# A change to a kernel

A Trainium2 kernel in raw Bass. Each change is traced through the code before it is run; then its result is given, and at the end why.

## The inputs

From the reference program:

~~~python
D_MODEL = 1024
BATCH = 1
SEQ = 256
DEPTH = 1
DEC_BATCH = 1
DEC_SEQ = 1024
PAST_LEN = 128
D_MIX = D_MODEL
CONV_W = D_MIX // 2
CONV_K = 3
N_HEADS = 4
V_DIM = (D_MIX // 2) // N_HEADS
QK_DIM = V_DIM // 2
QK_W = N_HEADS * QK_DIM
V_W = N_HEADS * V_DIM
N_GATES = 4
CHUNK = 128
N_EXPERTS = 16
EXPERT_FF = 1024
CAPACITY_FACTOR = 2
EPS = 1e-6
SPLITS = (CONV_W, 2 * CONV_W, 3 * CONV_W,
          3 * CONV_W + QK_W, 3 * CONV_W + 2 * QK_W,
          3 * CONV_W + 2 * QK_W + V_W, 3 * CONV_W + 2 * QK_W + 2 * V_W)
D_IN = 3 * CONV_W + 2 * QK_W + 2 * V_W + N_GATES * N_HEADS
kernel_name = "hybrid_conv_mlstm_ec_moe_encoder"
_drawn_inputs = setup_inputs
def setup_inputs(seed: int = 0) -> dict:
    key = jax.random.key(seed)
    ks = jax.random.split(key, 16)
    f32 = jnp.float32
    x_prompt = jax.random.normal(ks[0], (BATCH, SEQ, D_MODEL), f32)
    x_sample = jax.random.normal(ks[1], (DEC_BATCH, DEC_SEQ, D_MODEL), f32)
    norm1_g = 1.0 + 0.05 * jax.random.normal(ks[2], (DEPTH, D_MODEL), f32)
    w_in = jax.random.normal(ks[3], (DEPTH, D_MODEL, D_IN), f32) * D_MODEL ** -0.5
    conv_w = jax.random.normal(ks[4], (DEPTH, CONV_K, CONV_W), f32) * CONV_K ** -0.5
    i_bias = 0.1 * jax.random.normal(ks[5], (DEPTH, 2, N_HEADS), f32)
    f_bias = jnp.linspace(3.0, 6.0, N_HEADS, dtype=f32)[None, None, :] + \
        0.1 * jax.random.normal(ks[6], (DEPTH, 2, N_HEADS), f32)
    gate_bias = jnp.stack([i_bias[:, 0], f_bias[:, 0], i_bias[:, 1], f_bias[:, 1]], axis=1)
    head_norm_g = 1.0 + 0.05 * jax.random.normal(ks[7], (DEPTH, V_W), f32)
    w_out = jax.random.normal(ks[8], (DEPTH, D_MIX, D_MODEL), f32) * D_MIX ** -0.5
    norm2_g = 1.0 + 0.05 * jax.random.normal(ks[9], (DEPTH, D_MODEL), f32)
    w_router = jax.random.normal(ks[10], (DEPTH, D_MODEL, N_EXPERTS), f32) * D_MODEL ** -0.5
    w_gate = jax.random.normal(ks[11], (DEPTH, N_EXPERTS, D_MODEL, EXPERT_FF), f32) * D_MODEL ** -0.5
    w_up = jax.random.normal(ks[12], (DEPTH, N_EXPERTS, D_MODEL, EXPERT_FF), f32) * D_MODEL ** -0.5
    w_down = jax.random.normal(ks[13], (DEPTH, N_EXPERTS, EXPERT_FF, D_MODEL), f32) * EXPERT_FF ** -0.5
    final_g = 1.0 + 0.05 * jax.random.normal(ks[14], (D_MODEL,), f32)
    return {"x_prompt": x_prompt, "x_sample": x_sample, "norm1_g": norm1_g, "w_in": w_in,
            "conv_w": conv_w, "gate_bias": gate_bias, "head_norm_g": head_norm_g, "w_out": w_out,
            "norm2_g": norm2_g, "w_router": w_router, "w_gate": w_gate, "w_up": w_up,
            "w_down": w_down, "final_g": final_g}
def setup_inputs(seed=0):
    import zlib
    import numpy as np
    out = dict(_drawn_inputs(seed))
    spreads = {}
    factors = {'head_norm_g': 2.889, 'norm2_g': 3.206}
    for name, (base, spread) in spreads.items():
        noise = np.random.default_rng([zlib.crc32(name.encode()), seed]).standard_normal(out[name].shape)
        drawn = base * np.exp(spread * noise) if base else spread * noise
        out[name] = __import__('jax').numpy.asarray(drawn.astype(out[name].dtype))
    for name, factor in factors.items():
        out[name] = (out[name] * factor).astype(out[name].dtype)
    return out
~~~

## The kernel

This version passes the check below. Parts that the changes do not touch are left out, as marked.

~~~python
from contextlib import ExitStack
import concourse.bass as bass
from concourse import mybir
ALU = mybir.AluOpType
ACT = mybir.ActivationFunctionType
AX_X = mybir.AxisListType.X
F32 = mybir.dt.float32
F32R = mybir.dt.float32r
BF16 = mybir.dt.bfloat16
U32 = mybir.dt.uint32
P = 128
NEG = -1.0e30
# ... lines 13 to 22 left out
def hybrid_conv_mlstm_moe(nc, x_prompt, x_sample, norm1_g, w_in, conv_w, gate_bias, head_norm_g, w_out,
                          norm2_g, w_router, w_gate, w_up, w_down, final_g, y_prompt, y_sample):
    D = x_prompt.shape[2]
    SP_, SS_ = x_prompt.shape[1], x_sample.shape[1]
    T = SP_ + SS_
    KD = D // P
    NT = T // P
    NTP = SP_ // P
    CW = conv_w.shape[2]
    H = gate_bias.shape[2]
    DV = (D // 2) // H
# ... lines 34 to 39 left out
    CAPP, CAPS = 2 * SP_ // NE, 2 * SS_ // NE
# ... lines 41 to 46 left out
    assert (D, DV, DK, H, CAPS) == (1024, 128, 64, 4, 128) and SP_ % 256 == 0 and SS_ % 512 == 0
# ... lines 48 to 51 left out
    qk_d = nc.dram_tensor("qk_d", (4, P, T), F32).ap()
    v_d = nc.dram_tensor("v_d", (T, VW), F32).ap()
    o_d = nc.dram_tensor("o_d", (T, VW), F32).ap()
    conv_d = nc.dram_tensor("conv_d", (CW // P, P, T), F32).ap()
    negm_d = nc.dram_tensor("negm_d", (2 * H, T), F32).ap()
    inter_d = nc.dram_tensor("inter_d", (2 * H, T), F32).ap()
    decay_d = nc.dram_tensor("decay_d", (2 * H, NT), F32).ap()
    state_d = nc.dram_tensor("state_d", (NT, P, 2, 2 * VPAD), F32).ap()
    acc_d = nc.dram_tensor("acc_d", (T, D), F32).ap()
    tok_d = nc.dram_tensor("tok_d", (T, D), F32).ap()
    groups = [(0, SP_)] + [(SP_ + i * 512, 512) for i in range(SS_ // 512)]
# ... lines 63 to 72 left out
    NCH = len(chunks)
    pgroups = []
    for j, (kind, _, part) in enumerate(chunks):
# ... lines 76 to 98 left out
    staged = [i for i, g in enumerate(pgroups) if g[1] in ("k", "q", "v", "o", "gb")]
    stage_no = {i: s for s, i in enumerate(staged)}
    of_chunk = {j: [i for i, g in enumerate(pgroups) if g[0] == j] for j in range(NCH)}
# ... lines 102 to 109 left out
    with out:
# ... lines 111 to 114 left out
        psum = out.enter_context(nc.psum_tensor("psum", [P, 8, 512], F32))
# ... lines 116 to 120 left out
        def stage_buffers(specs, *inner):
            got = {}
            with ExitStack() as s:
                for n, shape, dt in specs:
# ... lines 125 to 130 left out
        def overlay(skip, *specs):
            return stage_buffers([("below_" + specs[0][0], [P, skip // 4], F32)] + list(specs))
        def size(specs):
            return sum((int(np_prod(shape[1:])) * (2 if dt == BF16 else 4) + 31) // 32 * 32 for _, shape, dt in specs)
# ... lines 135 to 139 left out
        HN = [("hn_hi", [P, KD, T], F32R), ("hn_nar", [P, KD, 2 * T], BF16)]
# ... lines 141 to 144 left out
                ("st1", [P, 4, NT], F32), ("eps1", [P, 1], F32)]
        GATES = [("graw", [P, KD, 4 * H], F32), ("GA", [P, T], F32), ("gates_rest", [P, 1880], F32)]
        STATES = [("kT1", [P, 2, 2, 2, P], F32), ("v1", [P, 2, 2, H, VPAD], F32), ("wk", [P, 2, H, DK], F32),
                  ("ST", [P, 2, 2, 2, VPAD], F32), ("dcb", [P, 2, 2, NT], F32)]
        TAPS = [("gcS", [P, 2, T], F32), ("CU", [P, 2, T + 4], F32)]
        CONV = [("CV", [P, 2, T], F32)]
        b = stage_buffers(HN + WEIGHTS + STAGE + KEPT + GATES,
                          [("xa", [P, NT, D], F32), ("sq1", [P, D], F32), ("GT", [P, NT, P], F32)],
                          [("R", [ROWS, 5, T], F32), ("LI", [ROWS, T], F32), ("LF", [ROWS, T], F32),
                           ("MM", [ROWS, T], F32), ("TM", [P, T], F32)],
                          STATES + TAPS + CONV)
        def narrow(kind, k, t0, w):
            off = kind * SP_ + t0 if t0 < SP_ else 2 * SP_ + kind * (T - SP_) + t0 - SP_
            return b["hn_nar"][:, k, off:off + w]
        LOW, HIGH, EVERY = 0, 1, slice(0, KD)
        whi, wnar = (b["whi0"], b["whi1"]), (b["wnar0"], b["wnar1"])
        at_weights = size(HN)
        at_stage = at_weights + size(WEIGHTS)
        at_gates = at_stage + size(STAGE) + size(KEPT)
        at_states = at_gates + size(GATES)
        at_taps = at_states + size(STATES)
        at_conv = at_taps + size(TAPS)
# ... lines 167 to 179 stand in the diff
        d.update(overlay(at_weights + 3 * SLOT + 2 * WIDE, ("xs", [P, 2, D], F32)))
        d.update(overlay(at_stage, ("x1", [P, 2, D], F32)))
        d.update(overlay(at_conv, ("tk", [P, 2, D], F32), ("g2b", [P, D], F32)))
        scan_small = [("negm", [P, 2, 2 * H, P], F32), ("SD", [P, 2 * H, P], F32), ("hgc", [P, H], F32),
                      ("g2c", [P, KD], F32), ("wr", [P, KD, NE], F32), ("sm", [P, 2, 16], F32),
                      ("ms", [P, 2, 3, H + 1], F32), ("nlm", [P, 2], F32)]
        scan_in = [("kTs", [P, 2, 2, P], F32), ("qz", [P, 2, H, P], F32), ("vs", [P, 2, H, VPAD], F32),
                   ("inter", [P, 2, 4, P], F32), ("sts", [P, 2, 2, 2, VPAD], F32)]
        scan_work = [("E", [P, 2, 2 * H, P], F32), ("qs", [P, 2 * H, P], F32), ("hb", [P, H, DV], F32),
                     ("ht", [P, H, DV], F32), ("mix", [P, H, DV], F32), ("junkh", [P, H, DV], F32)]
        assert size(scan_small) <= size(GATES) and size(scan_in) <= size(STATES) and size(scan_work) <= size(TAPS)
        d.update(overlay(at_gates, *scan_small))
        d.update(overlay(at_states, *scan_in))
        d.update(overlay(at_taps, *scan_work))
        d.update(overlay(size(HN[:1]), ("router", [P, KD, T], F32)))
        router = d["router"][:, 3, 0:SP_].rearrange("p (k e) -> p k e", k=KD)
        quarter_sums, expert_sum = d["router"][:, 2, 0:P], d["router"][:, 2, P:P + NE]
# ... lines 197 to 203 stand in the diff
        def out_raw(k):
            return d["woraw0"][:, k, :] if k < 4 else d["woraw4"][:, k, SP_:T]
        def out_hi(k):
# ... lines 207 to 214 stand in the diff
        GV = keep("GV", [SEL, P])
        GI = keep("GI", [SEL, P], U32)
        GIF = keep("GIF", [SEL, P])
        GV2 = keep("GV2", [NE, P])
        GI2 = keep("GI2", [NE, P])
        from_first = keep("from_first", [NE, P])
        GC = keep("GC", [P, NE, 2])
        IDX = keep("IDX", [P, NE, 2], U32)
        last_idx = keep("last_idx", [P, 1], U32)
        RAW, RING = 8, 6
        PIECE = KD * CH
        f = stage_buffers([
            ("eraw", [P, RAW, PIECE], F32), ("ehi", [P, RING, PIECE], F32R), ("elo", [P, RING, PIECE], BF16),
            ("xg", [P, D], F32), ("xgp", [P, CH], F32),
            ("xc1", [P, KD, 2, NC], F32R), ("xb", [P, 2, KD, NC], BF16),
            ("gu", [P, 2, 2, 2, NC], F32), ("sg", [P, 2, NC], F32), ("hid", [P, KF, NC], F32),
            ("hc", [P, KF, 2, CAPS], F32R), ("hbf", [P, KF, CAPS], BF16),
            ("yt", [P, D], F32), ("yp", [P, CH], F32),
            ("idx", [P, 2, 2], U32), ("gcol", [P, 2], F32)],
            [("xc0", [P, KD, 2, NC], F32R)],
            [("spare", [P, KD * 2 * NC], F32)])
        xc = (f["xc0"], f["xc1"])
        spare = f["spare"]
        same_token = spare[:, 2 * D:2 * D + P]
        fs = spare[:, 2 * D + P:2 * D + P + 4 * NT].rearrange("p (a n) -> p a n", a=4)
        fl = spare[:, 2 * D + 2 * P:2 * D + 2 * P + 10].rearrange("p (a n) -> p a n", a=5)
        eps = spare[:, 2 * D + 2 * P + 32:2 * D + 2 * P + 33]
        gains = colS[:, :, :].rearrange("p a c -> p (a c)")
        gf, gfq = gains[:, 0:D], gains[:, D:D + CH]
        FINAL = [0, 1, 8, 9, 2, 3, 4, 5, 6, 7]
        FINAL_BATCHES = [(0, 4), (4, NT)]
        def final_tile(n):
            if n < 8:
                return f["eraw"][:, n // 2, D * (n % 2):D * (n % 2) + D]
            return spare[:, D * (n - 8):D * (n - 8) + D]
        S = {n: sem("s_" + n) for n in (
            "bar act_ch dve_ch pool_ch "
            "x_in0 x_in1 x_in2 x_in3 x_in4 g1_in g1_small const zeroed small_in sumsq rooted xn_done xT_ps hn_hi hn_lo hn_nar "
            "w_in0 w_in1 gT_ps w_hid w_hi w_lo w_nar proj ev_act ev_dve st0 st1 st2 st3 "
# ... lines 254 to 260 stand in the diff
            "gu_ps gu_add sg_done hid_done hc_hi hc_lo hb_bf dn_ps y_done scat settled "
            "conv_done cvl_done aff_out g2b_in tk_scaled gf_in f_in0 f_in1 f_in2 f_in3 f_in4 f_sum f_root f_y f_out f_out_p f_gath f_same f_row f_sq f_quart f_done f_set").split()}
        x_in = (S["x_in0"], S["x_in1"], S["x_in2"], S["x_in3"], S["x_in4"])
        w_ind, stg = (S["w_in0"], S["w_in1"]), (S["st0"], S["st1"], S["st2"], S["st3"])
        l1, ld = (S["l1_0"], S["l1_1"]), (S["ld0"], S["ld1"])
        ldm = (S["ldm0"], S["ldm1"])
        ld_mix, ld_x = (S["ld_mix0"], S["ld_mix1"]), (S["ld_x0"], S["ld_x1"])
        wo_in, st_out = (S["wo_in0"], S["wo_in4"], S["wo_in5"], S["wo_in6"], S["wo_in7"]), (S["st_out0"], S["st_out1"])
        x1_out, tk_out = (S["x1_out0"], S["x1_out1"]), (S["tk_out0"], S["tk_out1"])
        er = (S["er0"], S["er1"], S["er2"], S["er3"], S["er4"], S["er5"], S["er6"], S["er7"])
        f_in = (S["f_in0"], S["f_in1"], S["f_in2"], S["f_in3"], S["f_in4"])
        def barrier(eng, k):
            eng.drain().then_inc(S["bar"], 1)
            eng.wait_ge(S["bar"], 5 * k)
        def arrive(eng):
            eng.drain().then_inc(S["bar"], 1)
        def rows_of(row):
            return row.partition_broadcast(P).rearrange("p a n -> p (a n)")
        seqs = [(0, NTP), (NTP, NT)]
        fwd = list(range(NT))
        bwd = [c for lo, hi in seqs for c in range(hi - 1, lo - 1, -1)]
        starts = [lo for lo, _ in seqs]
        def natural(ap2, lo, hi):
# ... lines 284 to 318 left out
        def _(sp):
# ... lines 320 to 397 left out
            def load_mix(n):
                s, t = n % 2, tokens_of(n)
                if n >= 2:
                    sp.wait_ge(S["mxl_done"], n - 1)
                sp.dma_start(og[:, s, :], o_d[t, :]).then_inc(ld_mix[s], 16)
                sp.dma_start(cvs[:, s, :, :], conv_d[:, :, t].rearrange("r p t -> p r t")).then_inc(ld_mix[s], 16)
            def load_x(n):
                if n >= 2:
                    sp.wait_ge(S["x1_done"], 2 * (n - 1))
# ... lines 407 to 411 left out
            with nc.allow_non_contiguous_dma(reason="router columns and norm weights by row"):
                sp.dma_start(d["wr"][:, :, :], w_router[0].rearrange("(k p) n -> p k n", p=P)).then_inc(S["cst_in"], 16)
                sp.dma_start(d["g2c"][:, :], norm2_g[0].rearrange("(k p) -> p k", p=P)).then_inc(S["cst_in"], 16)
                sp.dma_start(d["hgc"][:, :], head_norm_g[0].rearrange("(k p) -> p k", p=P)).then_inc(S["cst_in"], 16)
# ... lines 416 to 423 left out
            for k in range(4, KD):
                sp.dma_start(out_raw(k), w_out[0, k * P:(k + 1) * P, :]).then_inc(wo_in[k - 3], 16)
# ... lines 426 to 446 left out
            def load_weights(e, s, first=False):
                for j in range(NB):
                    if first and j == 0:
                        sp.wait_ge(S["o_ps"], 2 * NT)
# ... lines 451 to 481 left out
            for k, n in enumerate(FINAL):
# ... lines 483 to 485 left out
            for k, n in enumerate(FINAL):
# ... lines 487 to 490 left out
        def _(pool):
# ... lines 492 to 499 left out
            def tokens_narrow(n):
                pool.wait_ge(S["hn_hi"], n + 1)
                pool.tensor_copy(narrow(HIGH, EVERY, n * P, P), b["hn_hi"][:, :, n * P:(n + 1) * P].bitcast(F32)
# ... lines 503 to 519 left out
                pool.dma_start(dst, b["stage"][:, s, 0:w]).then_inc(stg[s], 16)
                if i == of_chunk[0][-1]:
                    clear_rows()
                if i == COLUMNS_AT - 1:
                    pool.wait_ge(S["rows_nat"], 1)
                    pool.wait_ge(S["rows_exp"], 9)
                    with nc.allow_non_contiguous_dma(reason="one decay a chunk"):
                        for dr in range(2):
                            rows, dst = slice(32 * dr, 32 * dr + H), slice(4 * dr, 4 * dr + 4)
                            pool.dma_start(negm_d[dst, :], b["R"][rows, 4, :]).then_inc(S["rows_out"], 16)
                            pool.dma_start(inter_d[dst, :], b["R"][rows, 3, :]).then_inc(S["rows_out"], 16)
                            last = (P - 1, 0)[dr]
                            pool.dma_start(decay_d[dst, :], b["R"][rows, 3, last::P][:, 0:NT]
                                           ).then_inc(S["rows_out"], 16)
            def store_state(i):
                pool.wait_ge(S["st_upd"], i + 1)
                for dr, c in ((0, fwd[i]), (1, bwd[i])):
                    pool.dma_start(state_d[c, :, dr, :], b["ST"][:, i % 2, dr, :, :].rearrange("p a n -> p (a n)")
                                   ).then_inc(st_out[i % 2], 16)
            def select_causal(n):
                pool.wait_ge(S["e_exp"], n + 1)
                for dr, sign in ((0, 1), (1, -1)):
                    e = d["E"][:, n % 2, H * dr:H * dr + H, :]
# ... lines 543 to 548 stand in the diff
                if n >= 1:
                    pool.wait_ge(S["num_ps"], n)
                for dr in range(2):
                    for half in range(2):
                        q = pool.tensor_tensor(d["qs"][:, H * dr + half:H * dr + H:2, :], d["qz"][:, s, half::2, :],
                                               d["inter"][:, s, 2 * dr:2 * dr + 2, :], ALU.mult)
                q.then_inc(S["qs_done"], 1)
            def late_tokens(m):
                if m == LATE:
                    pool.wait_ge(S["g2b_in"], 16)
                else:
                    pool.wait_ge(S["aff_done"], NT)
                pool.wait_ge(S["tk_scaled"], m - LATE + 1)
                pool.tensor_tensor(d["tk"][:, m % 2, :], d["tk"][:, m % 2, :], g2b, ALU.mult
                                   ).then_inc(S["tk_done"], 1)
                pool.wait_ge(S["tk_done"], m + 1)
                pool.dma_start(tok_d[tokens_of(m), :], d["tk"][:, m % 2, :]).then_inc(tk_out[m % 2], 16)
            in_last = of_chunk[NCH - 1]
            for n in range(3):
                tokens_narrow(n)
            for i in range(in_last[0]):
                if i == KEYS_AT[0]:
                    store_state(0)
                if i in STATE_AT:
                    store_state(STATE_AT.index(i) + 1)
                if i == STATE_AT[-1]:
                    for s in range(2):
                        pool.wait_ge(st_out[s], 32 * (NT // 2))
                    pool.memset(d["qz"][:, :, :, :], 0.0).then_inc(S["padded"], 1)
                if i in staged:
                    store_group(i)
                for n in NARROW_AFTER.get(i, ()):
                    tokens_narrow(n)
            store_group(in_last[0])
            select_causal(0)
            store_group(in_last[1])
            scale_queries(0)
            select_causal(1)
            store_group(in_last[2])
# ... lines 588 to 595 stand in the diff
                    pool.wait_ge(S["x1_done"], 2 * (m + 1))
                    pool.dma_start(acc_d[t, :], d["x1"][:, m % 2, :]).then_inc(x1_out[m % 2], 16)
                if 1 <= n < NT - 1:
# ... lines 599 to 604 stand in the diff
                    pool.wait_ge(S["tk_done"], m + 1)
                    pool.dma_start(tok_d[t, :], d["tk"][:, m % 2, :]).then_inc(tk_out[m % 2], 16)
            for m in range(NS, NT):
                late_tokens(m)
            for s in range(2):
                pool.wait_ge(x1_out[s], 16 * (NT // 2))
                pool.wait_ge(tk_out[s], 16 * (NT // 2))
            pool.sem_inc(S["bar"], 1)
            pool.wait_ge(S["bar"], 5)
            for s, credit in ((S["gu_add"], 2), (S["hid_done"], 1)):
                pool.sem_inc(s, credit)
            tok_quarters = tok_d.rearrange("t (j n) -> (t j) n", j=4)
            acc_quarters = acc_d.rearrange("t (j n) -> (t j) n", j=4)
            def settle():
                pool.sem_inc(S["settled"], 1)
            def copy_indices(e):
                pool.tensor_copy(f["idx"][:, 0, :], IDX[:, bass.ds(e, 1), :].rearrange("p a n -> p (a n)")
                                 ).then_inc(S["idx_cp"], 1)
            def gather(idx):
                settle()
                pool.indirect_dma_start(f["xg"][:, :], None, tok_d,
                                        bass.IndirectOffsetOnAxis(ap=idx[:, 0:1], axis=0)
                                        ).then_inc(S["gath"], 16)
# ... lines 628 to 691 left out
        def _(act):
# ... lines 693 to 697 left out
            def token_sums(i, lo, hi):
                act.wait_ge(x_in[i], 16 * (BATCHES[i][1] - BATCHES[i][0]))
                for n in range(lo, hi):
                    if n >= 1:
                        act.wait_ge(S["sumsq"], n)
                    act.activation(b["sq1"][:, :], b["xa"][:, n, :], ACT.Square, scale=D ** -0.5,
# ... lines 704 to 709 left out
            def split_narrow(j):
# ... lines 711 to 713 left out
                act.activation(wnar[j % 2][:, HIGH, :, 0:CH], whi[j % 2][:, :, 0:CH].bitcast(F32), ACT.Copy
                               ).then_inc(S["w_nar"], 1)
            def split_high(j, k0=0, k1=KD):
# ... lines 717 to 719 left out
                for k in range(k0, k1):
# ... lines 721 to 759 left out
            act.activation(b["wnar0"][:, HIGH, :, CH:CHG], b["graw"][:, :, :], ACT.Copy)
# ... lines 761 to 794 left out
            def gate_rows_out():
                act.wait_ge(S["small_in"], 16 * 7)
                act.wait_ge(S["gT_ps"], 1)
                for k, (t0, w) in enumerate(groups):
# ... lines 799 to 843 left out
            def out_high(k):
# ... lines 845 to 850 left out
                act.activation(out_hi(k), out_raw(k), ACT.Copy, scale=d["hgc"][:, k - 4:k - 3] if k >= 4 else 1.0
                               ).then_inc(S["wo_hi"], 1)
            def conv_high(n):
                act.wait_ge(ld_mix[n % 2], 16 * 2 * (n // 2 + 1))
                if n >= 2:
                    act.wait_ge(S["o_ps"], 2 * (n - 1))
                act.activation(mxh[:, n % 2, 0:4, :], cvs[:, n % 2, :, :], ACT.Copy).then_inc(S["mxh_done"], 1)
            def heads_high(n):
                act.wait_ge(S["mixT_ps"], n + 1)
                act.activation(mxh[:, n % 2, 4:8, :], psum[:, 5, :].rearrange("p (k t) -> p k t", k=4),
                               ACT.Copy).then_inc(S["mxh_done"], 1)
# ... lines 862 to 867 left out
            def logit_parts(m):
# ... lines 869 to 871 left out
                act.activation(quarter_sums, psum[:, logit_bank(m), SP_:SP_ + P], ACT.Copy).then_inc(S["part_done"], 1)
            def token_squares(m):
                act.wait_ge(S["x1_done"], 2 * (m + 1))
                if m >= 1:
                    act.wait_ge(S["sum2"], m)
                act.activation(d["junk"][:, :], d["x1"][:, m % 2, :], ACT.Square, scale=D ** -0.5,
# ... lines 878 to 889 left out
            def residual_out(m, h):
                act.wait_ge(S["x1_done"], 2 * m + h)
                act.wait_ge(S["o_ps"], 2 * m + h + 1)
# ... lines 893 to 896 left out
                act.activation(d["x1"][:, m % 2, 512 * h:512 * h + 512], psum[:, 6 + h, :], ACT.Copy
                               ).then_inc(S["x1_done"], 1)
# ... lines 899 to 903 left out
            for n in range(NT + 2):
# ... lines 905 to 920 left out
                if n < NT:
                    act.wait_ge(S["den_done"], n + 1)
                    if n >= 1:
                        act.wait_ge(S["ht_done"], n)
# ... lines 925 to 927 left out
                    i.then_inc(S["hb_done"], 1)
# ... lines 929 to 932 left out
                    act.wait_ge(S["ht_done"], n + 1)
                    if n >= 1:
                        act.wait_ge(S["hsum"], n)
# ... lines 936 to 938 left out
                    i.then_inc(S["hsum"], 1)
# ... lines 940 to 966 left out
            act.activation(AFF[PROMPT:SEL, 0:SP_], psum[0:NE, 1, 0:SP_], ACT.Copy).then_inc(S["aff_out"], 1)
# ... lines 968 to 1004 left out
            def final_sums(k0, k1):
                for k in range(k0, k1):
# ... lines 1007 to 1009 left out
                    act.activation(f["yt"][:, :], final_tile(FINAL[k]), ACT.Square, scale=D ** -0.5,
# ... lines 1011 to 1058 left out
            k0, k1 = FINAL_BATCHES[1]
            act.wait_ge(S["f_sum"], k1)
            act.activation(fs[:, 1, k0:k1], fs[:, 0, k0:k1], ACT.Sqrt, bias=eps).then_inc(S["f_root"], 1)
            act.wait_ge(S["f_row"], 1)
            act.activation(psum[:, 2, 0:CH], f["yp"][:, :], ACT.Square, scale=D ** -0.5, accum_out=fl[:, 3, 0:1]
                           ).then_inc(S["f_sq"], 1)
            act.wait_ge(S["f_row"], 3)
            act.activation(psum[:, 0:2, :].rearrange("p a n -> p (a n)"), f["yt"][:, :], ACT.Square, scale=D ** -0.5,
# ... lines 1067 to 1072 left out
        def _(dve):
# ... lines 1074 to 1089 left out
            def tokens_low(n):
                dve.wait_ge(S["hn_hi"], n + 1)
                dve.tensor_tensor(narrow(LOW, EVERY, n * P, P), psum[:, 2 * (n % 2):2 * (n % 2) + 2, :]
                                  .rearrange("p a (k t) -> p (a k) t", k=4),
                                  b["hn_hi"][:, :, n * P:(n + 1) * P].bitcast(F32), ALU.subtract
# ... lines 1095 to 1105 left out
            def split_low(j, k0=0, k1=KD):
                if j == 0 and k0 == 0:
# ... lines 1108 to 1110 left out
                for k in range(k0, k1):
                    w = dve.scalar_tensor_tensor(wnar[j % 2][:, LOW, k, 0:CH], b["wraw"][:, j % 2, k, :],
                                                 b["g1c"][:, k:k + 1], whi[j % 2][:, k, 0:CH].bitcast(F32),
                                                 ALU.mult, ALU.subtract)
# ... lines 1115 to 1128 left out
            dve.tensor_tensor(b["wnar0"][:, LOW, :, CH:CHG], b["graw"][:, :, :], b["whi0"][:, :, CH:CHG].bitcast(F32),
                              ALU.subtract)
# ... lines 1131 to 1153 left out
            def gate_rows():
# ... lines 1155 to 1157 left out
                ch(dve.scalar_tensor_tensor(b["GA"][r, :], b["GA"][r, :], 0.0, b["TM"][r, :], ALU.min, ALU.subtract))
# ... lines 1159 to 1170 left out
                ch(dve.tensor_tensor(b["LI"][:, :], b["LI"][:, :], b["LF"][:, :], ALU.subtract))
# ... lines 1172 to 1182 left out
                dve.tensor_tensor(by_chunk(b["GA"]), by_chunk(b["LI"]), ends, ALU.subtract).then_inc(S["rows_t"], 1)
# ... lines 1184 to 1191 left out
                dve.tensor_tensor(by_chunk(b["LI"]), b["mst"][:, :].rearrange("r (c a) -> r c a", a=1)
                                  .to_broadcast([ROWS, NT, P]), by_chunk(b["MM"]), ALU.subtract
# ... lines 1194 to 1234 left out
            def residual(n, h):
                dve.wait_ge(S["o_ps"], 2 * n + h + 1)
                if h == 0:
                    dve.wait_ge(ld_x[n % 2], 16 * (n // 2 + 1))
                    if n >= 2:
                        dve.wait_ge(x1_out[n % 2], 16 * (n // 2))
                        if n - 2 < LATE:
                            dve.wait_ge(S["tk_done"], n - 1)
                        else:
                            dve.wait_ge(S["tk_scaled"], 1)
                    else:
                        for q in range(NST):
                            dve.wait_ge(stg[q], 16 * len([g for g in staged if stage_no[g] % NST == q]))
                dve.tensor_tensor(d["x1"][:, n % 2, 512 * h:512 * h + 512], psum[:, 6 + h, :],
                                  d["xs"][:, n % 2, 512 * h:512 * h + 512], ALU.add).then_inc(S["x1_done"], 1)
            def decayed_scores(n):
                dve.wait_ge(S["e_done"], n + 1)
                dve.wait_ge(S["s_ps"], n + 1)
                if n >= 1:
                    dve.wait_ge(S["num_ps"], n)
                for dr in range(2):
                    i = dve.tensor_tensor(d["SD"][:, H * dr:H * dr + H, :], psum[:, 0, :]
                                          .rearrange("p (h t) -> p h t", h=H), d["E"][:, n % 2, H * dr:H * dr + H, :],
                                          ALU.mult)
# ... lines 1259 to 1265 stand in the diff
                dve.memset(router[:, :, NE:QUARTERS], 0.0)
                dve.tensor_tensor(router[:, :, 0:NE], d["wr"][:, :, :], d["g2c"][:, :].rearrange("p (k a) -> p k a", a=1)
                                  .to_broadcast([P, KD, NE]), ALU.mult)
                ch(dve.tensor_tensor(expert_sum, ident[:, 0:NE], ident[:, QUARTERS:QUARTERS + NE], ALU.add))
                for j in (2, 3):
                    i = dve.tensor_tensor(expert_sum, expert_sum, ident[:, QUARTERS * j:QUARTERS * j + NE], ALU.add)
                    if j == 2:
                        ch(i)
                i.then_inc(S["router"], 1)
            def denominators(n):
                s = n % 2
                dve.wait_ge(S["num_ps"], n + 1)
                den = psum[:, 1:5, 0:2 * VPAD].rearrange("p a (b c) -> p a b c", c=VPAD)[:, :, :, DV]
                floor = colS[:, colslot(ORDER[n], 2), :]
                low, inv = d["sm"][:, s, 8:16], d["sm"][:, s, 0:8]
                for dr in range(2):
                    i = dve.scalar_tensor_tensor(low[:, 4 * dr:4 * dr + 4].rearrange("p (a c) -> p a c", a=2),
                                                 den[:, 2 * dr:2 * dr + 2, :], -1.0,
                                                 floor[:, 32 * dr:32 * dr + H].rearrange("p (c a) -> p a c", a=2),
                                                 ALU.mult, ALU.max)
                ch(i)
                ch(dve.tensor_tensor(low.rearrange("p (a c) -> p a c", a=4), den,
                                     low.rearrange("p (a c) -> p a c", a=4), ALU.max))
                dve.reciprocal(inv, low).then_inc(S["den_done"], 1)
            def head_sums(n):
                dve.wait_ge(S["den_done"], n + 1)
                dve.wait_ge(S["hb_done"], n + 1)
                if n >= 1:
                    dve.wait_ge(S["hsum"], n)
                for h in range(H):
                    i = dve.scalar_tensor_tensor(d["ht"][:, h, :],
                                                 psum[:, 1 + h % 2, VPAD * (h // 2):VPAD * (h // 2) + DV],
                                                 d["sm"][:, n % 2, by_half(h):by_half(h) + 1], d["hb"][:, h, :], ALU.mult, ALU.add)
                i.then_inc(S["ht_done"], 1)
# ... lines 1300 to 1306 stand in the diff
                dve.wait_ge(S["hsum"], n + 1)
                if n >= 2:
                    dve.wait_ge(S["sum2"], m + 1)
                    inverse_root(d["ms"][:, s, 1, :], d["ms"][:, s, 0, :], d["ms"][:, s, 2, :])
                    logit_bias(m)
                else:
                    inverse_root(d["ms"][:, s, 1, 0:H], d["ms"][:, s, 0, 0:H], d["ms"][:, s, 2, 0:H])
            def head_mix(n):
                s = n % 2
                dve.wait_ge(ld_mix[s], 16 * 2 * (n // 2 + 1))
                if n >= 1:
                    dve.wait_ge(S["mixT_ps"], n)
                for h in range(H):
                    i = dve.scalar_tensor_tensor(d["mix"][:, h, :], d["ht"][:, h, :], d["ms"][:, s, 1, h:h + 1],
                                                 og[:, s, h * DV:(h + 1) * DV], ALU.mult, ALU.mult)
# ... lines 1322 to 1328 stand in the diff
                ch(dve.tensor_scalar(d["ms"][:, :, 2, 0:1], d["ms"][:, :, 0, H:H + 1], EPS, None, ALU.add))
                dve.wait_ge(S["rooted"], len(BATCHES) + 1)
                polish(d["ms"][:, :, 1, H:H + 1], d["ms"][:, :, 2, 0:1], d["ms"][:, :, 2, H:H + 1])
            def logit_peak(m):
                dve.wait_ge(S["lg_ps"], m + 1)
                ch(dve.tensor_reduce(d["nlm"][:, m % 2:m % 2 + 1], psum[:, logit_bank(m), 0:NE], AX_X, ALU.max, negate=True))
            def logit_bias(m):
                dve.tensor_tensor(logit_max[:, m, 0:1], d["nlm"][:, m % 2:m % 2 + 1], d["ms"][:, m % 2, 1, H:H + 1], ALU.mult
                                  ).then_inc(S["lgmax"], 1)
            def affinities(m):
                dve.wait_ge(S["exps"], m + 1)
                ch(dve.reciprocal(logit_max[:, m, 2:3], logit_max[:, m, 1:2]))
                dve.tensor_scalar(aff[:, m, :], aff[:, m, :], logit_max[:, m, 2:3], None, ALU.mult
                                  ).then_inc(S["aff_done"], 1)
            def tokens_out(m):
                q = m % 2
                if m == 0:
                    dve.wait_ge(S["g2b_in"], 16)
                if m >= 2:
                    dve.wait_ge(tk_out[q], 16 * (m // 2))
                dve.scalar_tensor_tensor(d["tk"][:, q, :], d["x1"][:, q, :], d["ms"][:, q, 1, H:H + 1], g2b,
                                         ALU.mult, ALU.mult).then_inc(S["tk_done"], 1)
            split_low(2)
            gate_rows()
            for j in range(3, NCH):
# ... lines 1354 to 1362 left out
                if chunks[j][0] == "gc" and chunks[j][2] == 0:
                    dve.wait_ge(S["colT_ps"], 3)
                    dve.wait_ge(S["rows_out"], 16 * 6)
                    for m in range(2):
                        for col in (0, SP_ + 1, SP_ + 2, T + 3):
                            i = dve.memset(b["CU"][:, m, col:col + 1], 0.0)
                    ch(i)
                for i in of_chunk[j]:
# ... lines 1371 to 1379 left out
                    off = 1 if t0 < SP_ else 3
                    if kind == "u":
# ... lines 1382 to 1384 left out
                        if i in (of_chunk[j][2], of_chunk[j][5]):
                            dve.wait_ge(S["ev_dve"], ev_at[i][1])
                            for s0, n, o in ((0, SP_, 0), (SP_, SS_, 2)):
# ... lines 1388 to 1476 left out
            ch(dve.tensor_tensor(GIF[0:NE, :], GIF[0:NE, :], GI2[:, :], ALU.subtract))
            ch(dve.tensor_tensor(GIF[0:NE, :], GIF[0:NE, :], from_first[:, :], ALU.mult))
            dve.scalar_tensor_tensor(GIF[0:NE, :], GIF[0:NE, :], float(SP_), GI2[:, :], ALU.add, ALU.add
# ... lines 1480 to 1489 left out
            dve.tensor_scalar(last_idx[:, :], IDX[:, NE - 1, 0:1], -float(SP_), None, ALU.add)
            def low(e, s, j):
                dve.wait_ge(S["ehi"], NB * e + j + 1)
                dve.tensor_tensor(f["elo"][:, j % RING, :], f["eraw"][:, raw_slot(s, j), :],
                                  f["ehi"][:, j % RING, :].bitcast(F32), ALU.subtract).then_inc(S["elo"], 1)
            def tokens_low(e, s, g, bank):
                dve.wait_ge(S["xc_hi"], 3 * e + g + 1)
                dve.tensor_tensor(token_slots(xc[s][:, :, 1, :], g), token_psum(bank, g),
                                  token_slots(xc[s][:, :, 0, :], g).bitcast(F32), ALU.subtract
# ... lines 1499 to 1510 left out
            def hidden_low(e, p):
                dve.wait_ge(S["hc_hi"], 4 * e + p + 1)
                dve.tensor_tensor(f["hc"][:, 2 * p:2 * p + 2, 1, :], f["hid"][:, 2 * p:2 * p + 2, 0:CAPS],
                                  f["hc"][:, 2 * p:2 * p + 2, 0, :].bitcast(F32), ALU.subtract
# ... lines 1515 to 1548 left out
            def scale_final(k0, k1):
                for k in range(k0, k1):
# ... lines 1551 to 1581 left out
        def _(pe):
# ... lines 1583 to 1597 left out
                for dr in range(2):
                    for pr in range(2):
                        tr = pe.transpose(psum[:, 0, dr * QK + pr * P:dr * QK + (pr + 1) * P],
                                          b["kT1"][:, i % 2, dr, pr, :], ident[:, :])
                tr.then_inc(S["kT_ps"], 1)
            def chunk_sums(i):
                pe.wait_ge(S["wk_done"], i + 1)
                if i >= 1:
                    pe.wait_ge(S["st_upd"], i + 1)
                for dr in range(2):
                    for pr in range(2):
                        for half in range(2):
                            h = 2 * pr + half
                            mm = pe.matmul(psum[64 * half:64 * half + 64, 1 + dr, VPAD * pr:VPAD * pr + VA],
                                           b["wk"][:, dr, h, :], b["v1"][:, i % 2, dr, h, 0:VA], start=True, stop=True)
                mm.then_inc(S["u_ps"], 1)
            def project(n, h, k0=0, k1=KD):
                if k0 == 0 and h == 0:
                    pe.wait_ge(S["cvl_done"], n + 1)
                if k0 == 0 and n >= 1:
                    pe.wait_ge(S["xT_done"], 2 * (n - 1) + h + 1)
                c = slice(512 * h, 512 * h + 512)
                with_x = joint(n) and (n, h) != (NS, 0)
# ... lines 1621 to 1631 stand in the diff
                    if with_x:
                        pe.wait_ge(ld_x[n % 2], 16 * (n // 2 + 1))
                        mm = pe.matmul(psum[:, 6 + h, :], ident[:, :], d["xs"][:, n % 2, c], start=False, stop=True)
                    mm.then_inc(S["o_ps"], 1)
            def scores(n):
                pe.wait_ge(ld[n % 2], 16 * NLD * (n // 2 + 1))
                if n >= 1:
                    pe.wait_ge(S["sd_done"], n)
                for h in range(H):
                    mm = pe.matmul(psum[:, 0, h * P:(h + 1) * P], d["kTs"][:, n % 2, h // 2, :],
                                   d["qz"][:, n % 2, h, :], start=True, stop=True)
                mm.then_inc(S["s_ps"], 1)
            def transpose_rows(m, h):
                pe.wait_ge(S["x1_done"], 2 * m + h + 1)
                for k in range(4):
                    tr = pe.transpose(psum[:, 6 + h, k * P:(k + 1) * P],
                                      d["x1"][:, m % 2, 512 * h + k * P:512 * h + (k + 1) * P], ident[:, :])
                tr.then_inc(S["xT_ps2"], 1)
            def logit_products(m):
                pe.wait_ge(S["xT_done"], 2 * m + 2)
                if m == 0:
                    pe.wait_ge(S["router"], 1)
                if joint(m):
                    pe.wait_ge(S["ht_done"], NT)
                else:
                    pe.wait_ge(S["mxl_done"], m + 2)
                for k in range(KD):
                    rows = slice(QUARTERS * (k % 4), QUARTERS * (k % 4 + 1))
                    mm = pe.matmul(psum[rows, logit_bank(m), SP_:SP_ + P], router[:, k, :], d["xT"][:, k, :],
# ... lines 1661 to 1667 left out
            def numerators(n):
                pe.wait_ge(S["sd_done"], n + 1)
                pe.wait_ge(S["qs_done"], n + 1)
                if n >= 1:
                    pe.wait_ge(S["ht_done"], n)
# ... lines 1673 to 1685 left out
            def transpose_heads(n):
                if n >= 2:
                    pe.wait_ge(S["exps"], n - 1)
                if n >= 1:
                    pe.wait_ge(S["mxl_done"], n)
                else:
                    pe.wait_ge(S["ev_dve"], ev_at[NG - 1][1])
                pe.wait_ge(S["mix_done"], n + 1)
                for h in range(H):
                    tr = pe.transpose(psum[:, 5, h * P:(h + 1) * P], d["mix"][:, h, :], ident[:, :])
                tr.then_inc(S["mixT_ps"], 1)
# ... lines 1697 to 1722 left out
            def low_first_tiles():
                pe.wait_ge(S["w_nar"], 1)
                for g, of_x, of_w in ((0, LOW, HIGH), (0, HIGH, LOW), (1, HIGH, LOW), (1, LOW, HIGH)):
                    if of_x == LOW:
# ... lines 1727 to 1730 left out
                    for k in range(KD):
                        mm = pe.matmul(result(g), narrow(of_x, k, g * P, P), wnar[0][:, of_w, k, 0:CHG], start=False,
                                       stop=(k == KD - 1 and (g, of_x) in ((0, HIGH), (1, LOW))))
                    if (g, of_x) in ((0, HIGH), (1, LOW)):
                        mm.then_inc(S["proj"], 1)
            def low_part(i, first):
# ... lines 1737 to 1744 left out
                for k in range(KD):
                    for of_x, of_w in ((LOW, HIGH), (HIGH, LOW)):
# ... lines 1747 to 1749 left out
                        mm = pe.matmul(result(i), lhs, rhs, start=(first and k == 0 and of_x == LOW),
                                       stop=(not first and k == KD - 1 and of_x == HIGH))
                return mm
            AFTER = {1: (2, 3)}
            AFTER.update({n - 2: (n,) for n in range(4, NT)})
# ... lines 1755 to 1758 left out
            for i, (j, kind, part, m, t0, w) in enumerate(pgroups):
# ... lines 1760 to 1784 left out
                if i == of_chunk[1][0]:
                    pe.wait_ge(S["hn_lo"], NT)
                    pe.wait_ge(S["ev_act"], ev_at[of_chunk[0][-1]][1])
                    for n in range(NT):
                        where = next(k for k, (t0, w) in enumerate(groups) if t0 <= n * P < t0 + w)
# ... lines 1790 to 1802 left out
            for n in range(1, NT + 2):
# ... lines 1804 to 1827 left out
                if n == NT - 1:
                    pe.wait_ge(S["aff_done"], NS - 1)
                    pe.wait_ge(S["ht_done"], NT)
# ... lines 1831 to 1861 left out
            def token_columns(e, g, bank):
# ... lines 1863 to 1870 left out
                for k, x in enumerate(rows):
# ... lines 1872 to 1884 left out
            def down(e, s, q):
                j = 8 + q
                last = q == 3
                def full_columns(kk, h):
                    return slice(kk * D + 512 * h, kk * D + 512 * h + 512)
# ... lines 1890 to 1904 left out
                def prompt_rows():
                    for kk in range(2):
                        k = 2 * q + kk
                        for i in range(4):
                            c = slice(kk * D + CH * i, kk * D + CH * (i + 1))
# ... lines 1910 to 1980 left out
~~~

## The check

Each version is built for the chip and then run in the instruction-level simulator with its race detector on. The run must end, and the outputs must be finite and agree with the reference within bounds. A version can fail by a data race, a semaphore race, a deadlock, NaN or inf, wrong values, a read of memory that it has not written, or a refusal by the build. The simulator fills memory that was never written with NaN and refuses most reads of bytes that still belong to an earlier tile. The race detector takes semaphore waits and drains, with what follows from them, as order. Queue order serves between TensorE's matmuls and transposes, except in the row-tile case below; on another engine it does not order a compute instruction's write after an earlier compute instruction's read, whatever the distance. It also counts as data races, when nothing orders them, two engines on one PSUM bank and 32-partition quadrant, reads included; two matmuls from different row tiles of one tiling mode into one bank and quadrant; and two Pool instructions in which different Q7 cores both read or both write the same 16 partitions, the cores being counted from each operand's start partition. A wait on an engine's compute instruction covers its earlier compute instructions. Most reads of SBUF or PSUM bytes last written under another tensor's name are refused, padding included.

## Change 1, to the kernel above

~~~diff
--- before.py
+++ after.py
@@ -167,13 +167,13 @@
         SLOT, WIDE = KD * CH * 4, KD * CHG * 4
         assert T - SP_ == D
         d = {}
-        for specs in ([("mxh", [P, KD, T], F32R), ("mxl", [P, KD, T], F32R)],
-                      [("woh4", [P, KD, T], F32R), ("wol4", [P, KD, T], F32R)],
+        for specs in ([("mxh", [P, KD, T], F32R), ("mxn", [P, KD, 2 * T], BF16)],
+                      [("woh4", [P, KD, T], F32R), ("won4", [P, KD, 2 * T], BF16)],
                       [("cvs", [P, KD, T], F32), ("woraw4", [P, KD, T], F32)]):
             d.update(stage_buffers(specs))
         d.update(overlay(size(HN[:1]), ("og", [P, KD, T], F32)))
         d.update(overlay(at_weights, ("woraw0", [P, 4, D], F32)))
-        d.update(overlay(at_weights, ("wol0", [P, 4, D], F32R)))
+        d.update(overlay(at_weights, ("won0", [P, 4, 2 * D], BF16)))
         d.update(overlay(at_weights + 2 * SLOT, ("woh0", [P, 2, D], F32R)))
         d.update(overlay(at_weights + 3 * SLOT + WIDE, ("woh2", [P, 2, D], F32R)))
         d.update(overlay(at_weights + 2 * SLOT + WIDE, ("xT", [P, KD, P], F32), ("junk", [P, D], F32)))
@@ -197,7 +197,7 @@
         QUARTERS = SP_ // KD
         spare_col = d["router"][:, 2, SP_ - 1:SP_]
         mxh = d["mxh"][:, 2:4, SP_:T].rearrange("p s (k t) -> p s k t", k=KD)
-        mxl = d["mxl"][:, 0:2, SP_:T].rearrange("p s (k t) -> p s k t", k=KD)
+        mxn = d["mxn"][:, 0:2, 2 * SP_:2 * T].rearrange("p s (a k t) -> p s a k t", a=2, k=KD)
         cvs = d["cvs"][:, 1, SP_:T].rearrange("p (s k t) -> p s k t", s=2, k=4)
         og = d["og"][:, 2, SP_:T].rearrange("p (s n) -> p s n", s=2)
         g2b = d["g2b"][:, :]
@@ -207,8 +207,8 @@
             if k < 4:
                 return d[("woh0", "woh2")[k // 2]][:, k % 2, :]
             return d["woh4"][:, k, SP_:T]
-        def out_lo(k):
-            return d["wol0"][:, k, :] if k < 4 else d["wol4"][:, k, SP_:T]
+        def out_narrow(k, a):
+            return d["won0"][:, k, a * D:(a + 1) * D] if k < 4 else d["won4"][:, k, 2 * SP_ + a * D:2 * SP_ + (a + 1) * D]
         HALF2, PROMPT = 32, 64
         SEL = PROMPT + NE
         AFF = keep("AFF", [SEL, SS_ // 2])
@@ -254,7 +254,7 @@
             "soft rows_t rows_exp rows_nat rows_out colT_ps "
             "cst_in dcb_in col_done wo_in0 wo_in4 wo_in5 wo_in6 wo_in7 wo_hi wo_lo l1_0 l1_1 kT_ps wk_done u_ps st_upd st_out0 st_out1 "
             "ld0 ld1 ldm0 ldm1 ld_mix0 ld_mix1 ld_x0 ld_x1 padded qs_done s_ps e_exp e_done sd_done num_ps router "
-            "den_done hb_done ht_done hsum mix_done mixT_ps mxh_done mxl_done o_ps x1_done "
+            "den_done hb_done ht_done hsum mix_done mixT_ps mxh_done mxl_done wo_nar mx_nar o_ps x1_done "
             "x1_out0 x1_out1 sum2 tk_done tk_out0 tk_out1 xT_ps2 xT_done "
             "lg_part part_done lg_ps lgmax exps aff_done choiceT_ps topk sel_done "
             "er0 er1 er2 er3 er4 er5 er6 er7 ehi elo idx_cp gath gath_p exT_ps xc_hi xc_lo xb_done "
@@ -543,6 +543,13 @@
                     i = pool.affine_select(out=e, in_=e, compare_op=ALU.is_ge, fill=0.0, base=0,
                                            pattern=[[0, H], [sign, P]], channel_multiplier=-sign)
                 i.then_inc(S["e_done"], 1)
+            def out_weights_narrow(k):
+                pool.wait_ge(S["wo_lo"], k + 1)
+                pool.tensor_copy(out_narrow(k, HIGH), out_hi(k).bitcast(F32)).then_inc(S["wo_nar"], 1)
+            def mix_narrow(n, k0):
+                pool.wait_ge(S["mxh_done"], 2 * n + (1 if k0 == 0 else 2))
+                pool.tensor_copy(mxn[:, n % 2, HIGH, k0:k0 + 4, :], mxh[:, n % 2, k0:k0 + 4, :].bitcast(F32)
+                                 ).then_inc(S["mx_nar"], 1)
             def scale_queries(n):
                 s = n % 2
                 pool.wait_ge(ld[s], 16 * NLD * (n // 2 + 1))
@@ -588,8 +595,17 @@
             scale_queries(1)
             select_causal(2)
             for i in in_last[3:]:
+                if i == in_last[-1]:
+                    for k in range(4):
+                        out_weights_narrow(k)
                 store_group(i)
+            mix_narrow(0, 0)
+            for k in range(4, KD):
+                out_weights_narrow(k)
+            mix_narrow(0, 4)
             for n in range(NT + 2):
+                if 1 <= n < NT:
+                    mix_narrow(n, 0)
                 if n >= 2:
                     m = n - 2
                     t = tokens_of(m)
@@ -599,6 +615,8 @@
                     scale_queries(n + 1)
                 if 1 <= n < NT - 2:
                     select_causal(n + 2)
+                if 1 <= n < NT:
+                    mix_narrow(n, 4)
                 if n >= 2 and m == LATE:
                     late_tokens(m)
                 elif n >= 2 and m < LATE:
@@ -1259,7 +1277,7 @@
                 i.then_inc(S["sd_done"], 1)
             def out_low(k):
                 dve.wait_ge(S["wo_hi"], k + 1)
-                dve.scalar_tensor_tensor(out_lo(k), out_raw(k), d["hgc"][:, k - 4:k - 3] if k >= 4 else 1.0,
+                dve.scalar_tensor_tensor(out_narrow(k, LOW), out_raw(k), d["hgc"][:, k - 4:k - 3] if k >= 4 else 1.0,
                                          out_hi(k).bitcast(F32), ALU.mult, ALU.subtract).then_inc(S["wo_lo"], 1)
             def router_weights():
                 dve.wait_ge(S["cst_in"], 16 * 3)
@@ -1300,7 +1318,7 @@
             def conv_low(n):
                 s = n % 2
                 dve.wait_ge(S["mxh_done"], 2 * n + 1)
-                dve.tensor_tensor(mxl[:, s, 0:4, :], cvs[:, s, :, :], mxh[:, s, 0:4, :].bitcast(F32), ALU.subtract
+                dve.tensor_tensor(mxn[:, s, LOW, 0:4, :], cvs[:, s, :, :], mxh[:, s, 0:4, :].bitcast(F32), ALU.subtract
                                   ).then_inc(S["cvl_done"], 1)
             def head_roots(n):
                 s, m = n % 2, n - 2
@@ -1322,7 +1340,7 @@
                 i.then_inc(S["mix_done"], 1)
             def heads_low(n):
                 dve.wait_ge(S["mxh_done"], 2 * n + 2)
-                dve.tensor_tensor(mxl[:, n % 2, 4:8, :], psum[:, 5, :].rearrange("p (k t) -> p k t", k=4),
+                dve.tensor_tensor(mxn[:, n % 2, LOW, 4:8, :], psum[:, 5, :].rearrange("p (k t) -> p k t", k=4),
                                   mxh[:, n % 2, 4:8, :].bitcast(F32), ALU.subtract).then_inc(S["mxl_done"], 1)
             def last_roots():
                 dve.wait_ge(S["sum2"], NT)
@@ -1621,11 +1639,15 @@
                 for k in range(k0, k1):
                     if n == 0:
                         pe.wait_ge(S["wo_lo"], k + 1)
+                        pe.wait_ge(S["wo_nar"], k + 1)
+                    if k0 == 0 and k == 0 and h == 0:
+                        pe.wait_ge(S["mx_nar"], 2 * n + 1)
                     if k == 4:
                         pe.wait_ge(S["mxl_done"], n + 1)
-                    xh, xl = mxh[:, n % 2, k, :], mxl[:, n % 2, k, :]
-                    wh, wl = out_hi(k)[:, c], out_lo(k)[:, c]
-                    for a, (x, w) in enumerate(((xh, wh), (xh, wl), (xl, wh))):
+                        pe.wait_ge(S["mx_nar"], 2 * n + 2)
+                    x, w = mxn[:, n % 2, :, k, :], [out_narrow(k, a)[:, c] for a in (LOW, HIGH)]
+                    for a, (x, w) in enumerate(((mxh[:, n % 2, k, :], out_hi(k)[:, c]), (x[:, HIGH, :], w[LOW]),
+                                                (x[:, LOW, :], w[HIGH]))):
                         mm = pe.matmul(psum[:, 6 + h, :], x, w,
                                        start=(k == 0 and a == 0), stop=(k == KD - 1 and a == 2 and not with_x))
                 if k1 == KD:
~~~

### Trace

1. Hunks in order.
- Overlays: `mxl` becomes `mxn` [P, KD, 2T] BF16, `wol4` becomes `won4` [P, KD, 2T] BF16, and `wol0` becomes `won0` [P, 4, 2D] BF16.
- Views: `mxn[p, s, a, k, t]`, and `out_narrow(k, a)` for `out_lo(k)`.
- Semaphores: `wo_nar` and `mx_nar` are added.
- Pool helpers: `out_weights_narrow(k)` waits `wo_lo`, reads `out_hi`, writes the HIGH half. `mix_narrow(n, k0)` waits `mxh_done`, reads `mxh`, writes HIGH of `mxn`.
- Pool order: four weight copies before the last `store_group`; then mix (0,0), weights 4 to 7, mix (0,4); two mix copies per loop trip.
- DVE: `out_low`, `conv_low`, `heads_low` write BF16 LOW halves.
- PE: `project` waits the new semaphores and uses BF16 operands for two of three products.

2. Bytes of the overlays. With T=1280, `[P, KD, 2T]` BF16 is 8·2560·2 = 40960 bytes, equal to 8·1280·4 before. `won0` is 4·2048·2 = 16384 bytes, as `wol0` was. No space grows. The `mxn` view takes columns 512 to 2560, 2048 = 2·8·128 elements, byte 1024 to 5120 of rows 0 and 1, exactly the former `mxl` bytes. `won4` row k at 512 + a·1024 begins at byte 1024, under `woraw4[:, k, 256:1280]`. `og` lies in row 2 and `router` in columns 0:256 of row 3 by their slices, apart from rows 0 and 1.

3. Does `out_low` destroy raw weights before reading them? It reads `out_raw(k)` element i at byte 4i and writes BF16 at byte 2i of the same row, so the write never leads the read in one ascending pass. The Trainium skill's VectorE page warns of overlapping operands in the two-port modes; this instruction has two SBUF tensor inputs, and that mode is described for a single source with both ports on it. Only row k is overwritten, so raw rows k+1 and up survive.

4. Who else still reads raw row k when Pool writes its upper half? ScalarE reads it in `out_high`, which increments `wo_hi`; DVE waits `wo_hi` k+1 and increments `wo_lo`; Pool waits `wo_lo` k+1. Both readers are behind that chain.

5. Are narrow bytes written under their own names before PE reads them? LOW of `won` comes from `out_low`, HIGH from `out_weights_narrow`, k = 0..7 each once, all under `won0` or `won4`. PE at n=0 waits `wo_lo` k+1 and `wo_nar` k+1 for each k. For `mxn`, LOW 0:4 is under `cvl_done`, LOW 4:8 under `mxl_done`, HIGH 0:4 under `mx_nar` 2n+1, HIGH 4:8 under 2n+2. The 2n+1 wait stands only at h=0; h=1 follows on the same queue where that call order holds, and the existing `cvl_done` wait has the same condition. The k=4 wait is met in both halves. Each read has a writer.

6. Do the counts agree? `mix_narrow` runs (0,0), (0,4), then (n,0), (n,4) for n=1..9: `mx_nar` is 1, 2, 3, 4 ... 20. At n=5 PE asks 11 and 12, the sixth pair; at n=9 it asks 19 and 20. `mxh_done` is waited at 2n+1 and 2n+2, the values `conv_low` and `heads_low` use. One engine increments each new semaphore and none is cleared, so no other increment can satisfy a wait.

7. Write after read on `mxn` slot n%2. `mix_narrow(2,0)` writes HIGH of slot 0, read by `project(0)`. It waits `mxh_done` 5, from `conv_high(2)`, which waited `o_ps` 2, the end of both halves of `project(0)`. For n=9 the wait is `o_ps` 16, covering project(7). The skill's PSUM page says matmuls complete in program order, so the last increment covers the earlier products. In the other direction `conv_high(n+2)` overwrites `mxh` read by Pool; `o_ps` 2(n+1) implies project(n) passed `mx_nar` 2n+2. Closed both ways.

8. First trip: may Pool write `mxn` HIGH while PE still reads the old `hn_nar` there? Upper columns of rows 0 and 1 held HIGH sample activations. Pool reaches `mix_narrow(0,0)` only after `store_group` of every group in the last chunk. The opening of `store_group` is left out, but it must send each evacuated result. `mxh_done` 1 follows loads and a ScalarE write over other retired sample storage too. No printed reader remains uncovered; the exact group wait is unseen.

9. Could the early four weight copies hang the last store? Pool waits `wo_lo` 4 before storing the last group. By the offsets, `won0` lies at the start of the weights and `woh0`, `woh2` at 2·SLOT and 3·SLOT+WIDE. The ScalarE and DVE call sites of `out_high` and `out_low` are left out. By this point select_causal(0) to (2) and scale_queries(0), (1) are issued, so no printed wait of k=0..3 needs the last store. Weights 4 to 7 come after all stores.

10. Loop deadlock check. `mix_narrow(0,4)` needs `heads_high(0)`: mix_done 1, num_ps 1, sd_done 1, qs_done 1; Pool has supplied e_done 3 and qs_done 2. At n=1, scale_queries(2) and select_causal(3) precede mix (1,4), which needs qs_done 3 and e_done 3, both issued by then. At n=2, mix (2,0) needs project(0), whose `mx_nar` 2 and `wo_nar` 8 are already issued. The x1 store of m=0 now follows it, but only `residual(2)` waits `x1_out` for that slot, and that needs project(2).

11. A middle trip, n=5: mix (5,0) needs project(3), already supplied through `mx_nar` 8. Mix (5,4) needs qs_done 6, from trip 4, and `exps` 4 through `transpose_heads`, which needs x1 of tile 3, whose slot was stored for tile 1 at trip 3. The tk store of m=3 comes later, and its successor in that slot is tile 5. At n=9, select_causal and scale_queries are finished, and for tile 9 `residual_out` asks for `tk_scaled` 1 rather than for `tk_done`. No printed cycle appears.

12. Legality. Pool touches only SBUF, all 128 partitions from 0, so each Q7 core keeps its own 16. Both operands of each narrow matmul are BF16, contiguous, 128 by 512; `a * D` with `a` in {0, 1} stays inside rows of 2048 and 2560. The tuple of products is built before the loop rebinds `x` and `w`. `start` is on k=0, a=0 and `stop` on the last as before.

13. Values. The high by high product stays F32R; only the correction terms are BF16, and low times low was already dropped. Rounding a correction to 8 bits leaves a residue far below that correction, and the input projection uses the same HIGH by LOW pairing.

14. Weighing. The riskiest new access is Pool's HIGH write into `mxn` slot n%2, closed by `act.wait_ge(S["o_ps"], 2 * (n - 1))` through `mxh_done`. What stays open is the unseen placement of `out_low` and early `project` calls against Pool's new blocking waits, which could only hang. The forecast is a pass.

Verdict before the run: it passes the check (chance of passing: 77 in 100).

### Result

The version passed the check. It also gave the right result on a Trainium2 chip.

## Why change 1 passed

A near version failed with a data race:

~~~text
RaceCondition: Single-core race (core 0)
READ(woraw4) without proper synchronization with prior op WRITE(won4) which is Pool instruction #135, but this READ is only synchronized with Pool instructions through #119.
Prior Instruction I-810 :  PL TensorCopy wait:S[s_wo_hi]>=5 out=[dt.bfloat16@won4_set+11776:[[20480, 128], [1, 1024]]] in=[dt.float32@woh4_set+5376:[[10240, 128], [1, 1024]]]  update:S[s_wo_nar]++1
[cut]
~~~

From that version to this one:

~~~diff
--- before.py
+++ after.py
@@ -545,5 +545,5 @@
                 i.then_inc(S["e_done"], 1)
             def out_weights_narrow(k):
-                pool.wait_ge(S["wo_hi"], k + 1)
+                pool.wait_ge(S["wo_lo"], k + 1)
                 pool.tensor_copy(out_narrow(k, HIGH), out_hi(k).bitcast(F32)).then_inc(S["wo_nar"], 1)
             def mix_narrow(n, k0):
~~~

The place that could most easily break is the HIGH half of `won0`/`won4`, which lies over raw weights still to be read. For k=4 it is elements 11776 to 12799 of `won4`, bytes 23552 to 25599. `out_raw(4)` covers bytes 21504 to 25599, so Pool overwrites the upper half of that raw row.

Both readers must finish first. ScalarE reads the row in `out_high` and increments `wo_hi`. DVE reads it in `out_low`, which waits `wo_hi` and increments `wo_lo`. `pool.wait_ge(S["wo_lo"], k + 1)` therefore orders Pool behind both.

The near version differs only in that wait, on `wo_hi`. That left Pool and DVE both released by the same increment, with nothing between them. The message shows this Pool copy, `wait:S[s_wo_hi]>=5`, k=4, writing `won4_set+11776`, against an unordered read of `woraw4`. The message does not name the reader; it is likely `out_low(4)`, since ScalarE's read precedes the `wo_hi` increment.

The deciding rule comes from code and message: an engine that overwrites an overlaid buffer must be ordered behind its last reader, and a wait on the producer of its own input does that only where that producer is itself ordered behind that reader. In the earlier kernel `out_low` itself overwrote the raw row, so no second writer existed. The simulator and the chip both passed this version; the near version on a chip is not run.

The trace in hindsight. Step 4 decided it: it asked who still reads raw row k and closed that with `wo_lo` k+1, the very line the near version lacks. Step 14 named the `mxn` slot as riskiest instead; the run shows the `won4` wait as a line that matters.

Step 10 is false in "only `residual(2)` waits `x1_out` for that slot": `residual` of tile 4 and Pool's tail loop wait on it as well. Neither makes a cycle. Step 12 is false in giving both operands of a narrow matmul as 128 by 512: the `w` slice is 128 by 512, but the `x` operand, one `k` of `mxn`, is 128 by 128. That does not touch the verdict.

Step 8 (the start of `store_group`), step 9 (the call sites), step 10 (parts of `residual_out`) and step 11 (the values behind `tk_scaled`, since `LATE` is not printed) rested on left-out lines. The pass settles, for this version, the hang left open in step 14.

To carry over. When a narrower copy is overlaid on its own source and a second engine writes part of it, check that this engine's wait covers the last reader of the source, not merely the producer of the value it copies.
